# A change to a kernel

A Trainium2 kernel in raw Bass. Each change is traced through the code before it is run; then its result is given, and at the end why.

## The inputs

From the reference program:

~~~python
D_MODEL = 1024
BATCH = 1
SEQ = 128
DEPTH = 2
DEC_BATCH = 1
DEC_SEQ = 256
PAST_LEN = 128
GRID_W = 64
D_CONV = 512
CONV_WIDTH = 31
N_HEADS_B = 4
HEAD_DIM_B = 64
D_ATTN = N_HEADS_B * 2 * HEAD_DIM_B
D_IN_EVEN = 2 * D_CONV + 3 * D_ATTN
D_MIX_OUT = D_CONV + D_ATTN
N_FOURIER_GROUPS = 4
N_EXPERT_GROUPS = 4
EXPERTS_PER_GROUP = 4
N_EXPERTS = N_EXPERT_GROUPS * EXPERTS_PER_GROUP
TOP_K_IN_GROUP = 2
D_EXPERT = 512
ROPE_BASE = 10000.0
Q_BLOCK = 128
N_ATTN_LAYERS = (DEPTH + 1) // 2
N_FOURIER_LAYERS = DEPTH // 2
EPS = 1e-6
kernel_name = 'hybrid_diffusion_conv_diffattn_fnet_hmoe_step'
~~~

The reference program's inputs, by name, type and shape:

~~~text
x_prompt: float32 [1, 128, 1024]
x_sample: float32 [1, 256, 1024]
cache_k: float32 [1, 1, 128, 4, 128]
cache_v: float32 [1, 1, 128, 4, 128]
c: float32 [1, 1024]
c_ctx: float32 [1024]
w_mod: float32 [2, 1024, 6144]
b_mod: float32 [2, 6144]
norm1_g: float32 [2, 1024]
norm2_g: float32 [2, 1024]
w_in_even: float32 [1, 1024, 2560]
conv_w: float32 [1, 31, 512]
conv_b: float32 [1, 512]
conv_ln_g: float32 [1, 512]
conv_ln_b: float32 [1, 512]
lambda_q1: float32 [1, 64]
lambda_k1: float32 [1, 64]
lambda_q2: float32 [1, 64]
lambda_k2: float32 [1, 64]
subln_g: float32 [1, 128]
w_out_even: float32 [1, 1024, 1024]
w_fnet: float32 [1, 1024, 1024]
w_router_group: float32 [2, 1024, 4]
b_router_group: float32 [2, 4]
w_router_expert: float32 [2, 1024, 16]
b_router_expert: float32 [2, 16]
w_gate_exp: float32 [2, 16, 1024, 512]
w_up_exp: float32 [2, 16, 1024, 512]
w_down_exp: float32 [2, 16, 512, 1024]
final_norm_g: float32 [1024]
~~~

## The kernel

This version passes the check below. Parts that the changes do not touch are left out, as marked.

~~~python
import numpy as np
import concourse.bass as bass
from concourse import mybir
from contextlib import ExitStack
D = 1024
TOK = 384
TB = 3
NE = 16
SLOTS = 2 * TOK
F = 512
UNIT = 2048
RAW, SPL = 6, 3
# ... lines 13 to 18 left out
BIG = 100000.0
CAP = 96
GROUPS = 3
# ... lines 22 to 42 left out
C_ID, C_TRI, C_ONE = 0, 128, 256
# ... lines 44 to 47 left out
C_HALF = 620
C_SC = 636
# ... lines 50 to 56 stand in the diff
    c = np.zeros((128, C_ALL), np.float32)
    p = np.arange(128)
# ... lines 59 to 64 left out
        for half, pos in enumerate((j // 64, j % 64)):
# ... lines 66 to 71 left out
    for b in range(4):
        c[:, C_EP + 17 * b:C_EP + 17 * b + 16] = (CAP * b + p)[:, None]
        c[:, C_EP + 17 * b + 16] = BIG
        c[:, C_P + b] = p + CAP * b
# ... lines 76 to 81 stand in the diff
        c[:, C_SEL + i] = p % 32 == i
# ... lines 83 to 98 left out
def build(nc, x_prompt, x_sample, cache_k, cache_v, c, c_ctx, w_mod, b_mod, norm1_g, norm2_g, w_in_even,
# ... lines 100 to 103 left out
    f32, f32r, i32 = mybir.dt.float32, mybir.dt.float32r, mybir.dt.int32
    ACT, ALU, AX = mybir.ActivationFunctionType, mybir.AluOpType, mybir.AxisListType
    ds = bass.ds
    ctx = ExitStack()
    with ctx:
        def sem(name):
            return ctx.enter_context(nc.semaphore(name))
        at = [16512]
        def place(name, words, dt=f32, shape=None, over=None):
            off = over if over is not None else at[0]
            if over is None:
                at[0] += -(-4 * words // 32) * 32
            return nc.alloc_sbuf_tensor_at(name, [128] + list(shape or [words]), dt, offset=off)
# ... lines 117 to 123 left out
        o_th, o_tl = at[0], at[0] + 12 * D
# ... lines 125 to 134 left out
        par = place("par", 6 * D, f32, [3, 2, D])
        mrt = place("mrt", 768, f32, [3, 256], over=o_par + 16 * D)
        bz = place("bz", 1024, f32, [4, 256], over=o_par + 20 * D)
# ... lines 138 to 143 left out
        o_s = at[0]
# ... lines 145 to 151 left out
        xg = place("xg", 1024, over=o_s)
        xg1 = place("xg1", 1024, over=o_h)
        sg = place("sg", 512, over=o_s + 4096)
        hid = place("hid", 512, over=o_s + 6144)
        yrow = place("yrow", 1024, over=o_s + 8192)
        yT = place("yT", 3 * D, f32, [8, TOK], over=o_s + 4096)
        lgT = place("lgT", TOK, over=o_s + 16896)
# ... lines 159 to 165 stand in the diff
        hTo = place("hTo", 512, f32, [4, 128], over=o_s + 16384)
        P = place("P", 3072, f32, [2, 2, 768], over=o_s)
        dftt = place("dftt", 2304, over=o_s + 12288)
        assert o_s + 12288 + 9216 <= end_s
        cst = place("cst", C_N)
# ... lines 171 to 188 left out
        lams = place("lams", 8)
        sub = place("sub", 128)
        wr = place("wr", 160, f32, [8, 20])
        brt = place("brt", 40, f32, [2, 20])
# ... lines 193 to 198 stand in the diff
        mxi = place("mxi", 8, i32)
        assert at[0] <= 229344, at[0]
        ps = ctx.enter_context(nc.psum_tensor("ps", [128, 8, 512], f32))
        ident = cst[:, C_ID:C_ID + 128]
        modd = nc.dram_tensor("modd", [4, 2, 3, D], f32).ap()
        def quads(t, row):
            return t[row::32, :]
        modx = nc.dram_tensor("modx", [3, 2, 3 * D], f32).ap()
# ... lines 207 to 218 stand in the diff
        s_hf, s_hfa, s_mh, s_ml = sem("first_h"), sem("first_h_act"), sem("first_hi"), sem("first_lo")
        s_gate, s_plain, s_pev = sem("gates_in"), sem("plain_used"), sem("plain_evac")
        s_mxs, s_mset, s_mdone = [sem(f"products_stored{i}") for i in range(2)], sem("set_in"), sem("set_done")
        s_sq, s_rstd, s_h = sem("sq_sum"), sem("rstd"), sem("h_ready")
# ... lines 223 to 233 stand in the diff
        s_yo, s_y = sem("proj_added"), sem("y_ready")
# ... lines 235 to 242 left out
        s_xsc, s_xtp, s_xT = sem("x_scattered"), sem("x_picked"), sem("x_T")
        s_xg = [sem(f"x_gathered{i}") for i in range(2)]
        s_sg, s_hid, s_hT = sem("silu_gate"), sem("hidden"), sem("hid_T")
# ... lines 246 to 251 stand in the diff
        s_dch, s_pch, s_ach = sem("dve_chain"), sem("pool_chain"), sem("act_chain")
        OV = [{n: sem(f"ov{l}_{n}") for n in ("g", "i", "u", "tp", "xt", "sg", "hid", "htp", "ht", "y", "st")}
# ... lines 254 to 257 left out
        hid_ps = ps[:, 2:5, 0:256].rearrange("p s (g n) -> p s g n", g=2)
# ... lines 259 to 264 stand in the diff
        block = ctx.enter_context(nc.Block())
        @block.sync
        def _(sp):
# ... lines 268 to 281 left out
            def load(r, src, k=None):
                if r >= RAW:
                    sp.wait_ge(*freed(r - RAW))
                dst = raw[:, r % RAW, :]
# ... lines 286 to 296 left out
            def overflow_loads(l):
                O = OV[l]
# ... lines 299 to 355 left out
        def hold(pool, signal, value):
            pool.wait_ge(signal, value)
            pool.sem_inc(s_hold, 1)
        def overflow_pool(pool, l):
            O = OV[l]
            pool.wait_ge(s_mx, l + 1)
            cnt = pool.value_load(mxi[0:1, 0:1], min_val=0, max_val=TOK)
            with pool.If(cnt > CAP):
                for b in (1, 2, 3):
                    with pool.Fori(0, NE) as e:
                        n0 = NE * (b - 1)
                        hold(pool, O["i"], e + (17 * (b - 1) + 1))
                        pool.indirect_dma_start(
                            out=xg[0:CAP, :], out_offset=None, in_=xs,
                            in_offset=bass.IndirectOffsetOnAxis(ap=gix[0:CAP, 0:1], axis=0),
                            bounds_check=SLOTS - 1, oob_is_err=False).then_inc(O["g"], 16)
# ... lines 372 to 379 stand in the diff
            def link(ins):
                n[0] += 1
                ins.then_inc(s_pch, 1)
                pool.wait_ge(s_pch, n[0])
# ... lines 384 to 391 stand in the diff
                for c in range(3):
                    pool.dma_start(quads(bz[:, c, :], i), b_mod[0, D * c:D * c + D].rearrange("(j n) -> j n", j=4)).then_inc(s_bmod, 16)
                pool.dma_start(quads(bz[:, 3, :], i), norm1_g[0].rearrange("(j n) -> j n", j=4)).then_inc(s_bmod, 16)
            nc.gpsimd.memset(zpad[:], 0.0).then_inc(s_zp, 1)
            def load_par(m):
                for cond in range(2):
                    pool.dma_start(par[:, 0:2, cond, :], modd[m, cond, 0:2, :].partition_broadcast(128)).then_inc(s_par, 16)
            def load_gate(m):
                pool.dma_start(par[:, 2, :, :], modd[m, :, 2, :].partition_broadcast(128)).then_inc(s_gate, 16)
# ... lines 401 to 420 left out
            for l in range(2):
# ... lines 422 to 424 left out
                if l == 0:
                    pool.wait_ge(s_plain, 7)
                    for i, v in enumerate((lambda_q1, lambda_k1, lambda_q2, lambda_k2)):
                        pool.dma_start(lamv[:, i, :], v[0].partition_broadcast(128)).then_inc(s_yin, 16)
                    pool.dma_start(lnb[:, 0, :], conv_ln_g[0].partition_broadcast(128)).then_inc(s_yin, 16)
                    pool.dma_start(lnb[:, 1, :], conv_ln_b[0].partition_broadcast(128)).then_inc(s_yin, 16)
                    pool.dma_start(sub[:], subln_g[0].partition_broadcast(128)).then_inc(s_yin, 16)
                    for m in range(2):
                        pool.dma_start(brt[:, m, 0:4], b_router_group[m].partition_broadcast(128)).then_inc(s_yin, 16)
                        pool.dma_start(brt[:, m, 4:20], b_router_expert[m].partition_broadcast(128)).then_inc(s_yin, 16)
# ... lines 435 to 440 stand in the diff
                            if tap > 1:
# ... lines 442 to 493 left out
                for t in range(TB):
                    for k in range(2):
                        pool.indirect_dma_start(
                            out=xs, out_offset=bass.IndirectOffsetOnAxis(ap=di[:, 3 * k + t:3 * k + t + 1], axis=0),
                            in_=h[:, t, :], in_offset=None, bounds_check=SLOTS - 1, oob_is_err=False).then_inc(s_xsc, 16)
                def gather(e):
                    for s in range(GROUPS):
                        pool.indirect_dma_start(
                            out=xg3[e % 2][:, s, :], out_offset=None, in_=xs4,
                            in_offset=bass.IndirectOffsetOnAxis(ap=stab[:, 16 * s + e:16 * s + e + 1], axis=0),
                            bounds_check=4 * SLOTS - 1, oob_is_err=False).then_inc(s_xg[e % 2], 16)
                def scatter(e):
                    pool.wait_ge(s_yev, NE * l + e + 1)
                    for s in range(GROUPS):
                        pool.indirect_dma_start(
                            out=ysl4, out_offset=bass.IndirectOffsetOnAxis(ap=stab[:, 16 * s + e:16 * s + e + 1], axis=0),
                            in_=yrow3[:, s, :], in_offset=None, bounds_check=4 * SLOTS - 1, oob_is_err=False).then_inc(s_ysc, 16)
                pool.wait_ge(s_zp, l + 2)
                pool.wait_ge(s_mx, l + 1)
                pool.wait_ge(s_xsc, 96 * (l + 1))
# ... lines 514 to 536 stand in the diff
                else:
                    pool.dma_start(par[:, 0, 0, :], final_norm_g.partition_broadcast(128)).then_inc(s_par, 16)
                if l == 0:
                    pool.wait_ge(s_gu, 1)
# ... lines 541 to 548 left out
        def _(pe):
            def mm(out, a, b, start, stop):
                return nc.tensor.matmul(out, a, b, start=start, stop=stop)
# ... lines 552 to 560 left out
            def plain(q, bank):
                r, kp = plain_ring(q), q % 4
                pe.wait_ge(s_raw[r % RAW], 16 * (r // RAW + 1))
                if q == 16:
                    pe.wait_ge(s_mrow, 3)
                if kp == 0 and q >= 20:
                    pe.wait_ge(s_pev, q // 4 - 4)
                w = raw[:, r % RAW, :].rearrange("p (k n) -> p k n", k=2)
                for k in range(2):
                    for j in range(4):
                        last = mm(ps[32 * j:32 * j + 32, bank, 0:256], cS[:, 2 * kp + k, :], w[:, k, 256 * j:256 * j + 256],
                                  kp + k == 0, kp + k == 4)
                last.then_inc(s_plain, 1)
# ... lines 574 to 583 left out
            def project(g0, l):
# ... lines 585 to 633 left out
                for t in range(TB):
                    last = mm(ps[:, 6, 20 * t:20 * t + 20], lgT[:, 128 * t:128 * t + 128], cst[:, C_SEL:C_SEL + 20], True, True)
                last.then_inc(s_lg, 1)
            pe.wait_ge(s_sil, 1)
            for q in range(4):
                plain(q, 6)
            pe.wait_ge(s_cst, 16)
# ... lines 641 to 651 stand in the diff
            for c in range(2):
# ... lines 653 to 657 left out
            for l in range(2):
                if l == 0:
# ... lines 660 to 687 left out
                    for q in range(8, 12):
                        plain(q, 7)
                    for i in range(4):
# ... lines 691 to 697 stand in the diff
                        if j == 3:
# ... lines 699 to 794 left out
                tri, one = cst[:, C_TRI:C_TRI + 128], cst[:, C_ONE:C_ONE + 128]
                sel = rt[:, 320:368]
# ... lines 797 to 799 left out
                def count(n, i, by):
                    return n if i is None else i * (2 * by) + n
# ... lines 802 to 834 left out
                def expert(e, i=None):
                    pe.wait_ge(s_xT, count(NE * l + e + 1, i, 1))
                    if e or l:
                        pe.wait_ge(s_hid, count(NE * l + e, i, 1))
                    into_hidden(e, 0, i)
                    into_hidden(e, 1, i)
                    if e:
                        pe.wait_ge(s_hT, count(NE * l + e, i, 1))
                        if e > 1 or l:
                            pe.wait_ge(s_yev, count(NE * l + e - 1, i, 1))
                        out_of_hidden(e - 1, 0, i)
                        out_of_hidden(e - 1, 1, i)
# ... lines 847 to 858 left out
                O = OV[l]
                pe.wait_ge(s_mx, l + 1)
                cnt = pe.value_load(mxi[0:1, 0:1], min_val=0, max_val=TOK)
                with pe.If(cnt > CAP):
                    for b in (1, 2, 3):
                        with pe.Fori(0, NE) as e:
# ... lines 865 to 871 left out
                            for u in range(6):
                                if u == 4:
                                    pe.wait_ge(O["hid"], e + (n0 + 1))
# ... lines 875 to 877 left out
                                    last.then_inc(O["htp"], 1)
                                    pe.wait_ge(O["ht"], e + (n0 + 1))
                                pe.wait_ge(O["w"][u % 2], e * 48 + 16 * (3 * n0 + u // 2 + 1))
                                if u < 4:
                                    w = wov[:, u % 2, :].rearrange("p (k n) -> p k n", k=4)
                                    for k in range(4):
                                        kk = 4 * (u % 2) + k
                                        last = mm(ps[0:CAP, 2 + u // 2, :], xTo[:, kk, 0:CAP], w[:, k, :], kk == 0, kk == 7)
                                else:
                                    w = wov[:, u % 2, :].rearrange("p (k n) -> p k n", k=2)
                                    for k in range(2):
                                        kk = 2 * (u - 4) + k
# ... lines 890 to 900 stand in the diff
            cnt = act.value_load(mxi[0:1, 0:1], min_val=0, max_val=TOK)
            with act.If(cnt > CAP):
                for b in (1, 2, 3):
                    with act.Fori(0, NE) as e:
                        n0 = NE * (b - 1)
                        act.wait_ge(O["tp"], e + (n0 + 1))
                        for j in range(2):
                            last = nc.scalar.activation(xTo[:, 4 * j:4 * j + 4, 0:CAP],
                                                        ps[:, j, :].rearrange("p (k n) -> p k n", k=4)[:, :, 0:CAP], ACT.Copy)
                        last.then_inc(O["xt"], 1)
                        act.wait_ge(O["u"], e * 6 + (6 * n0 + 4))
                        nc.scalar.activation(sg[0:CAP, :], ps[0:CAP, 2, :], ACT.Silu).then_inc(O["sg"], 1)
                        act.wait_ge(O["htp"], e + (n0 + 1))
                        nc.scalar.activation(hTo[:, :, 0:CAP], ps[:, 4, :].rearrange("p (k n) -> p k n", k=4)[:, :, 0:CAP],
# ... lines 915 to 921 stand in the diff
                n = 16 * (ring(g) // RAW + 1)
                act.wait_ge(s_raw[ring(g) % RAW], n if i is None else i * 16 + n)
                if WF <= g < WF + SPL:
                    act.wait_ge(s_dn, 2 * NE)
                elif g >= SPL:
                    act.wait_ge(s_unit, g - SPL + 1 if i is None else i * 6 + (g - SPL + 1))
                nc.scalar.activation(H[:, g % SPL, :], raw[:, ring(g) % RAW, :], ACT.Copy).then_inc(s_hi, 1)
            def squares(added=None):
                for t in range(TB):
                    if added is not None:
                        act.wait_ge(s_gu, added + t + 1)
                    nc.scalar.activation(h[:, t, :], y[:, t, :], ACT.Square, accum_out=small[:, t:t + 1]).then_inc(s_sq, 1)
            def t_hi(r):
                for t in range(TB):
                    act.wait_ge(s_tp, 3 * r + t + 1)
                    for b in range(2):
                        nc.scalar.activation(hTh[:, 4 * b:4 * b + 4, 128 * t:128 * t + 128],
                                             ps[:, 2 * t + b, :].rearrange("p (k n) -> p k n", k=4), ACT.Copy).then_inc(s_th, 1)
            def f_hi(q):
                act.wait_ge(s_s2, q + 1)
                for oc in range(2):
                    nc.scalar.activation(hTh[:, 2 * q + oc, :], ps[:, 4 + 2 * (q % 2) + oc, 0:TOK], ACT.Copy).then_inc(s_fh, 1)
            act.dma_start(cT[:, 0, :], c_ctx.rearrange("(p k) -> p k", p=128)).then_inc(s_cT, 16)
            act.dma_start(cT[:, 1, :], c[0].rearrange("(p k) -> p k", p=128)).then_inc(s_cT, 16)
            act.dma_start(cst[:], consts[:, 0:C_N]).then_inc(s_cst, 16)
# ... lines 947 to 950 left out
            act.wait_ge(s_cz, 1)
# ... lines 952 to 958 stand in the diff
                if ci >= 2:
                    act.wait_ge(s_mxs[ci % 2], 32 * (ci // 2))
                nc.scalar.activation(mrow2[:, ci % 2, :], ps[:, bank, 0:256], ACT.Copy).then_inc(s_pev, 1)
                act.wait_ge(s_pev, ci + 1)
                for cond in range(2):
                    act.dma_start(modx[ci // 3, cond, D * (ci % 3):D * (ci % 3) + D].rearrange("(j n) -> j n", j=4),
                                  quads(mrow2[:, ci % 2, :], cond)).then_inc(s_mxs[ci % 2], 16)
            def count(n, i, by):
                return n if i is None else i * (2 * by) + n
            for l in range(2):
# ... lines 969 to 978 left out
                if l == 0:
# ... lines 980 to 997 left out
                    def sigmoid_out(j, b):
# ... lines 999 to 1001 left out
                        nc.scalar.activation(sig[:], ps[:, b:b + 2, 0:TOK], ACT.Sigmoid).then_inc(s_sig, 1)
                    def qkv_out(j, b, dst):
                        act.wait_ge(s_unit, WIN + j + 1)
                        nc.scalar.activation(dst, ps[:, b:b + 3, 0:256], ACT.Copy).then_inc(s_qkv, 1)
                    def products(t0, t1):
                        for tap in range(t0, t1):
                            src = zpad[:, 0, tap:tap + CL]
                            if tap:
                                if tap > 2:
# ... lines 1011 to 1017 stand in the diff
                    sigmoid_out(0, 6)
# ... lines 1019 to 1034 left out
                    qkv_out(7, 4, h[:, :, 768:1024])
# ... lines 1036 to 1042 stand in the diff
                        act.wait_ge(s_atp, j + 1)
                        nc.scalar.activation(dst, ps[:, j, :].rearrange("p (k n) -> p k n", k=4), ACT.Copy,
# ... lines 1045 to 1055 left out
                    for u in range(12):
# ... lines 1057 to 1071 left out
                        dst = cat[:, t, 512 + 128 * hd:640 + 128 * hd]
# ... lines 1073 to 1088 left out
                        chunk_out(j)
# ... lines 1090 to 1097 stand in the diff
                        act.wait_ge(s_s1, q + 1)
                        for jj in range(2):
                            nc.scalar.activation(
                                P[:, q % 2, jj, :].rearrange("p (s n) -> p s n", s=2)[:, :, 128:384],
                                ps[:, 2 * jj + 1, :].rearrange("p (s n) -> p s n", s=2), ACT.Copy).then_inc(s_Pa, 1)
# ... lines 1103 to 1109 left out
                nc.scalar.activation(lgT[:], ps[:, 7, 0:TOK], ACT.Copy).then_inc(s_lgc, 1)
                act.wait_ge(s_rg, 2 * l + 1)
                nc.scalar.activation(rt[:, 72:84], rt[:, 60:72], ACT.Exp).then_inc(s_re, 1)
                act.wait_ge(s_rg, 2 * l + 2)
                nc.scalar.activation(rt[:, 303:306], rt[:, 300:303], ACT.Exp).then_inc(s_re, 1)
                def silu_gate(e, i=None):
                    act.wait_ge(s_pair, count(2 * (NE * l + e + 1), i, 2))
                    if e or l:
                        act.wait_ge(s_hid, count(NE * l + e, i, 1))
# ... lines 1119 to 1127 stand in the diff
                        y_rows(e - 1, i)
                act.wait_ge(s_xtp, l + 1)
                for b in range(2):
                    last = nc.scalar.activation(
                        xT[:, 0, :, 128 * b:128 * b + 128].rearrange("p s (k n) -> p k s n", k=4),
# ... lines 1133 to 1139 stand in the diff
                    expert(3, i)
                expert(14)
                expert(15)
# ... lines 1143 to 1145 left out
            for t in range(TB):
                act.wait_ge(s_h, 12 + t + 1)
                dst = y_prompt[0] if t == 0 else y_sample[0, 128 * (t - 1):128 * t, :]
                act.dma_start(dst, h[:, t, :]).then_inc(s_out, 16)
            act.wait_ge(s_out, 48)
        def route(dve, link, l):
# ... lines 1152 to 1164 left out
            ml, d, oh1, sel, oh2, ml2, pos, t16 = (v(132, 16), v(180, 16), v(228, 16), v(320, 16), v(368, 16), v(416, 16),
                                                  v(464, 16), v(512, 16))
            m1, m2 = rt[:, 276:279], rt[:, 279:282]
            dm, r, w1, w2, rp = rt[:, 300:303], rt[:, 303:306], rt[:, 306:309], rt[:, 309:312], rt[:, 312:315]
            df, gt, mx = rt[:, 560:566], rt[:, 640:708], rt[:, 708:709]
# ... lines 1170 to 1191 left out
            V.tensor_tensor(sel, oh1, oh2, ALU.add).then_inc(s_sel, 1)
# ... lines 1193 to 1200 left out
            cnt, c01, tot, rank = v(512, 16), rt[:, 416:432], rt[:, 432:448], rt[:, 568:571].unsqueeze(2)
            link(V.tensor_copy(cnt, ps[:, 7, 48:96].rearrange("p (t w) -> p t w", t=3)))
            link(V.tensor_copy(pos, ps[:, 7, 0:48].rearrange("p (t w) -> p t w", t=3)))
            link(V.tensor_tensor(c01, cnt[:, 0, :], cnt[:, 1, :], ALU.add))
# ... lines 1205 to 1210 stand in the diff
            link(V.memset(rt[:, 592:640], 0.0))
            sums = [rt[:, 592:616], rt[:, 616:640]]
            link(V.tensor_tensor(tot, c01, cnt[:, 2, :], ALU.add))
            link(V.tensor_copy(sums[0][:, 8:24], tot))
            for i, k in enumerate((1, 2, 4, 8)):
                a, b = sums[i % 2], sums[1 - i % 2]
                link(V.tensor_tensor(b[:, 8:24], a[:, 8:24], a[:, 8 - k:24 - k], ALU.add))
            off = sums[1][:, 8:24]
# ... lines 1219 to 1223 left out
            V.tensor_copy(di[:, 0:6], df).then_inc(s_route, 1)
# ... lines 1225 to 1230 left out
            link(V.tensor_tensor(gtab[:, 0:68], gt, cst[:, C_EP:C_EP + 68], ALU.add))
            for s in range(GROUPS):
                link(V.tensor_scalar(gt[:, 0:16], tot, cst[:, C_ET + s:C_ET + s + 1], 4 * BIG, ALU.is_le, ALU.mult))
                link(V.tensor_scalar(gt[:, 16:32], off, 4.0, cst[:, C_ES + s:C_ES + s + 1], ALU.mult, ALU.add))
                link(V.tensor_tensor(stab[:, 16 * s:16 * s + 16], gt[:, 0:16], gt[:, 16:32], ALU.add))
# ... lines 1236 to 1241 stand in the diff
            def link(ins):
                n[0] += 1
                ins.then_inc(s_dch, 1)
                dve.wait_ge(s_dch, n[0])
            def rest(g, i=None):
                dve.wait_ge(s_hi, g + 1 if i is None else i * 6 + (g + 1))
                nc.vector.tensor_tensor(L[:, g % SPL, :], raw[:, ring(g) % RAW, :], H[:, g % SPL, :].bitcast(f32),
                                        ALU.subtract).then_inc(s_lo, 1)
            def count(n, i, by):
                return n if i is None else i * (2 * by) + n
# ... lines 1252 to 1289 left out
            def project(g0):
# ... lines 1291 to 1303 left out
                for j in range(4):
# ... lines 1305 to 1320 left out
                    if j == 0:
                        dve.wait_ge(s_cbp, l + 1)
                        nc.vector.tensor_tensor(cb[:], ps[:, 3, 64:104].rearrange("p (c w) -> p c w", c=2),
                                                brt[:, l, :].unsqueeze(1).to_broadcast([128, 2, 20]), ALU.add).then_inc(s_cb, 1)
                    if j == 3:
                        last.then_inc(s_hj, 1)
                        nc.vector.memset(rt[:, 719:720], 0.0).then_inc(s_y, 1)
# ... lines 1328 to 1333 stand in the diff
                    dve.wait_ge(s_rstd, 1)
                    for t in range(TB):
# ... lines 1336 to 1371 left out
                    def glu(i, b):
                        dve.wait_ge(s_unit, WIN + 2 * i + 2)
                        dve.wait_ge(s_sig, i + 1)
                        for t0, t1, o in ((0, 128, PAD), (128, 384, ZS)):
# ... lines 1376 to 1382 stand in the diff
                    rest(WIN + 4)
# ... lines 1384 to 1389 left out
                        taps(ALONE + 7 * i, ALONE + 7 * i + 7)
# ... lines 1391 to 1397 stand in the diff
                        nk = 128 if u < 4 else 384
                        dve.wait_ge(s_sc, u + 1)
                        b = 2 * (u % 2)
                        nc.vector.tensor_reduce(out=small[:, 64 + 2 * u:66 + 2 * u], in_=ps[:, b:b + 2, 0:nk], axis=AX.X,
# ... lines 1402 to 1469 left out
                def x_transposed(e, i=None):
                    dve.wait_ge(s_xT, count(NE * l + e, i, 1))
                    dve.wait_ge(s_xg[e % 2], count(48 * ((NE // 2 - 1 + e % 2) * l + (e + 1) // 2), i, 24))
                    if e > 1 or l:
                        dve.wait_ge(s_pair, count(2 * (NE * l + e - 1), i, 2))
                    nc.vector.transpose(xT[:, e % 2, :, :].rearrange("p s (k n) -> p s k n", k=8),
                                        xg3[e % 2].rearrange("p s (n k) -> p s k n", k=8)).then_inc(s_xT, 1)
                def hidden(e, i=None):
                    dve.wait_ge(s_sg, count(NE * l + e + 1, i, 1))
                    if e or l:
                        dve.wait_ge(s_hT, count(NE * l + e, i, 1))
                    nc.vector.tensor_tensor(hid3, hid_ps[:, :, 1, :], sg3, ALU.mult).then_inc(s_hid, 1)
                    dve.wait_ge(s_hid, count(NE * l + e + 1, i, 1))
                    if e > 1 or l:
                        dve.wait_ge(s_dn, count(2 * (NE * l + e - 1), i, 2))
                    nc.vector.transpose(hT[:, e % 2, :, :].rearrange("p s (k n) -> p s k n", k=4),
                                        hid3.rearrange("p s (n k) -> p s k n", k=4)).then_inc(s_hT, 1)
                def expert(e, i=None):
                    if e + 1 < NE:
                        x_transposed(e + 1, i)
# ... lines 1490 to 1500 stand in the diff
                    for b in (1, 2, 3):
                        if b > 1:
                            dve.wait_ge(O["i"], 17 * (b - 1))
                        nc.vector.tensor_copy(gix[:, 0:1], gtab[:, 17 * b:17 * b + 1]).then_inc(O["i"], 1)
                        with dve.Fori(0, NE) as e:
                            dve.wait_ge(O["sg"], e + (NE * (b - 1) + 1))
# ... lines 1507 to 1521 stand in the diff
            for t in range(TB):
                dve.wait_ge(s_rstd, 4 + t + 1)
                nc.vector.scalar_tensor_tensor(out=h[:, t, :], in0=y[:, t, :], scalar=small[:, 3 + t:4 + t],
                                               in1=par[:, 0, 0, :], op0=ALU.mult, op1=ALU.mult).then_inc(s_h, 1)
# ... lines 1526 to 1549 left out
~~~

## The check

Each version is built for the chip and then run in the instruction-level simulator with its race detector on. The run must end, and the outputs must be finite and agree with the reference within bounds. A version can fail by a data race, a semaphore race, a deadlock, NaN or inf, wrong values, a read of memory that it has not written, or a refusal by the build. The simulator fills memory that was never written with NaN and refuses most reads of bytes that still belong to an earlier tile. The race detector takes semaphore waits and drains, with what follows from them, as order. Queue order serves between TensorE's matmuls and transposes, except in the row-tile case below; on another engine it does not order a compute instruction's write after an earlier compute instruction's read, whatever the distance. It also counts as data races, when nothing orders them, two engines on one PSUM bank and 32-partition quadrant, reads included; two matmuls from different row tiles of one tiling mode into one bank and quadrant; and two Pool instructions in which different Q7 cores both read or both write the same 16 partitions, the cores being counted from each operand's start partition. A wait on an engine's compute instruction covers its earlier compute instructions. Most reads of SBUF or PSUM bytes last written under another tensor's name are refused, padding included.

## Change 1, to the kernel above

~~~diff
--- before.py
+++ after.py
@@ -50,7 +50,9 @@
 C_SEL = 637
 C_ES = 657
 C_ET = 660
-C_N = 663
+C_EU = 663
+C_N = 666
+LATE = 2
 C_ALL = C_N + 128
 W_IN_ORDER = (2, 0, 3, 1, 4, 5, 6, 7, 8, 9)
 def constants():
@@ -76,6 +78,7 @@
     for s in range(GROUPS):
         c[:, C_ES + s] = 4 * (32 * s + p % 32) + p // 32
         c[:, C_ET + s] = 32 * s + p % 32
+        c[:, C_EU + s] = 32 * s + p % 32 + 1
     c[:, C_HALF:C_HALF + 16] = -0.5
     c[:, C_N:C_ALL] = 1 + p[None, :]
     for i in range(20):
@@ -159,7 +162,10 @@
         junk = place("junk", 768, f32, [3, 256], over=o_s + 18432)
         ga = place("ga", 1024, over=o_s + 12288)
         gb = place("gb", 1024, over=o_s + 16384)
-        pairs = [(ga, gb), (xg, yrow), (place("ga2", 1024, over=o_th), place("gb2", 1024, over=o_th + 4096))]
+        pairs = [(xg1[:], h[:, 1, :]), (h[:, 2, :], xg[:]), (ga[:], gb[:])]
+        yrow15 = place("yrow15", 768, f32, [3, 256], over=o_th + 9216)
+        share = place("share", LATE * GROUPS * TOK, f32, [LATE, GROUPS, TOK], over=o_tl)
+        wrow = place("wrow", 4 * TOK, f32, [4, TOK], over=o_s + 12288)
         oh = place("oh", 288, f32, [3, CAP], over=o_s + 12288)
         iota = place("iota", 128, over=o_s + 16384)
         xTo = place("xTo", 1024, f32, [8, 128], over=o_s + 12288)
@@ -193,6 +199,9 @@
         small = place("small", 160)
         rt = place("rt", 720)
         di = place("di", 8, i32)
+        die = place("die", 8, i32)
+        dio = place("dio", 8, i32)
+        wcol = place("wcol", 64, f32, [2, 32])
         gtab = place("gtab", 68, i32)
         stab = place("stab", 48, i32)
         gix = place("gix", 8, i32)
@@ -207,12 +216,13 @@
         xs = nc.dram_tensor("xs", [SLOTS, D], f32).ap()
         xs4 = xs.rearrange("r (j n) -> (r j) n", j=4)
         ysl = nc.dram_tensor("ysl", [SLOTS, D], f32).ap()
+        wcd = nc.dram_tensor("wcd", [2, 12, 128], f32).ap()
         ysl4 = ysl.rearrange("r (j n) -> (r j) n", j=4)
         s_raw = [sem(f"raw_loaded{i}") for i in range(RING)]
         s_hi, s_lo, s_unit = sem("unit_rounded"), sem("unit_split"), sem("unit_used")
         s_pair, s_dn = sem("gate_up_used"), sem("down_used")
         s_cst, s_small, s_yin, s_cT = sem("consts_in"), sem("small_in"), sem("y_in"), sem("cond_in")
-        s_bmod, s_zb = sem("bias_in"), sem("bias_zero")
+        s_bmod = sem("bias_in")
         s_sil, s_cz = sem("cond_silu"), sem("cond_zero")
         s_mrow, s_mst, s_par = sem("mod_row"), sem("gate_stored"), sem("par_in")
         s_yx, s_mtp, s_mcol = sem("x_in"), sem("mod_transposed"), sem("mod_columns")
@@ -223,11 +233,11 @@
         s_tp, s_th, s_tl = sem("transposed"), sem("t_hi"), sem("t_lo")
         s_sig, s_z, s_qkv = sem("sigmoid"), sem("glu"), sem("qkv_out")
         s_zp, s_rope = sem("pads_zero"), sem("rope")
-        s_cwt, s_cw = sem("taps_transposed"), sem("taps_ready")
+        s_cw = sem("taps_transposed_then_ready")
         s_cach, s_kv = sem("cache_in"), sem("kv_stored")
         s_atp, s_aT, s_sc, s_nm, s_p = sem("qk_transposed"), sem("qk_T"), sem("scores"), sem("neg_max"), sem("probs")
         s_w, s_wtp, s_wT, s_pv, s_o = sem("weights"), sem("w_transposed"), sem("w_T"), sem("pv"), sem("o_out")
-        s_lam, s_le, s_rso, s_on = sem("lam_dots"), sem("lam_exp"), sem("o_rstd"), sem("o_normed")
+        s_lam, s_rso, s_on = sem("lam_dots_then_exps"), sem("o_rstd"), sem("o_normed")
         s_tap, s_prod, s_ptap = sem("taps_added"), sem("tap_products"), sem("tap_products_added")
         s_conv, s_ztp, s_zv, s_rsz, s_zn, s_zs = (sem("conv_done"), sem("z_transposed"), sem("z_var"), sem("z_rstd"),
                                                  sem("z_normed"), sem("z_silu"))
@@ -246,6 +256,7 @@
         s_yev, s_ysc = sem("y_evac"), sem("y_scattered")
         s_iota, s_oh = sem("slots_in"), sem("slots_of_tokens")
         s_ga, s_gu = [sem(f"pair_gathered{t}") for t in range(TB)], sem("pair_used")
+        s_wcol, s_wrow, s_oc = sem("late_columns_then_pairs_zero"), sem("late_rows"), sem("late_added")
         s_dft, s_s1, s_Pa, s_Pd, s_s2 = sem("dft_in"), sem("dft_stage1"), sem("P_act"), sem("P_dve"), sem("dft_stage2")
         s_fh, s_fl = sem("f_hi"), sem("f_lo")
         s_out, s_hold = sem("out_stored"), sem("pool_held")
@@ -259,6 +270,7 @@
         sg3 = sg[:, 0:384].rearrange("p (s n) -> p s n", s=GROUPS)
         hid3 = hid[:, 0:384].rearrange("p (s n) -> p s n", s=GROUPS)
         yrow3 = yrow[:, 0:768].rearrange("p (s n) -> p s n", s=GROUPS)
+        late_ps = [ps[:, 0:4, 0:256], ps[:, 4:8, 256:512], ps[:, 0:4, 256:512]]
         xg3 = [t[:, 0:768].rearrange("p (s n) -> p s n", s=GROUPS) for t in (xg, xg1)]
         def expert_src(l, e, u):
             return wexp[u // 2][l, ds(e, 1), :, (u % 2) * UNIT:(u % 2 + 1) * UNIT].rearrange("a p n -> p (a n)")
@@ -372,8 +384,15 @@
                         hold(pool, O["y"], e * 2 + (2 * n0 + 2))
                         pool.indirect_dma_start(
                             out=ysl, out_offset=bass.IndirectOffsetOnAxis(ap=gix[0:CAP, 0:1], axis=0),
-                            in_=yrow[0:CAP, :], in_offset=None, bounds_check=SLOTS - 1, oob_is_err=False).then_inc(O["st"], 16)
+                            in_=h[0:CAP, 2, :], in_offset=None, bounds_check=SLOTS - 1, oob_is_err=False).then_inc(O["st"], 16)
                         hold(pool, O["st"], e * 16 + 16 * (n0 + 1))
+                for t in range(TB):
+                    hold(pool, O["i"], 51 + t + 1)
+                    for k, dst in enumerate(pairs[0]):
+                        pool.indirect_dma_start(
+                            out=dst, out_offset=None, in_=ysl,
+                            in_offset=bass.IndirectOffsetOnAxis(ap=dio[:, 3 * k + t:3 * k + t + 1], axis=0),
+                            bounds_check=SLOTS - 1, oob_is_err=False).then_inc(O["g"], 16)
         @block.gpsimd
         def _(pool):
             n = [0]
@@ -384,8 +403,7 @@
             def root(out, in_, tmp, scale, w, done):
                 link(nc.gpsimd.tensor_scalar(tmp, in_, scale, EPS, ALU.mult, ALU.add))
                 nc.gpsimd.tensor_tensor(out, tmp, cst[:, C_HALF:C_HALF + w], ALU.pow).then_inc(done, 1)
-            nc.gpsimd.memset(bz[:], 0.0).then_inc(s_zb, 1)
-            pool.wait_ge(s_zb, 1)
+            link(nc.gpsimd.memset(bz[:], 0.0))
             pool.dma_start(cwr[0:31, :], conv_w[0]).then_inc(s_small, 16)
             pool.dma_start(cwr[31:32, :], conv_b[0:1, :]).then_inc(s_small, 16)
             for i in range(2):
@@ -435,6 +453,8 @@
                     pool.wait_ge(s_h, 3)
                     pool.dma_start(ck[:], cache_k[0, 0].rearrange("s h e -> s (h e)")).then_inc(s_cach, 16)
                     pool.dma_start(cv[:], cache_v[0, 0].rearrange("s h e -> s (h e)")).then_inc(s_cach, 16)
+                    for i in range(2):
+                        pool.dma_start(ysl[TOK * i:TOK * i + TOK].rearrange("(t p) n -> p t n", p=128), y[:]).then_inc(s_cach, 16)
                     def taps(t0, t1):
                         for tap in range(t0, t1):
                             pool.wait_ge(s_prod, tap + 1)
@@ -514,23 +534,22 @@
                 pool.wait_ge(s_xtp, l + 1)
                 gather(1)
                 gather(2)
-                for e in range(1, NE):
+                for e in range(1, NE - LATE + 1):
                     if e + 2 < NE:
                         pool.wait_ge(s_xT, NE * l + e + 1)
                         gather(e + 2)
-                    if e == NE - 2 and l == 0:
+                    if e == NE - 4 and l == 0:
                         finish(2)
                     scatter(e - 1)
-                scatter(NE - 1)
-                pool.wait_ge(s_ysc, 768 * (l + 1))
-                overflow_pool(pool, l)
+                pool.wait_ge(s_ysc, 48 * (NE - LATE) * (l + 1))
+                pool.wait_ge(s_wcol, 2 * l + 2)
                 for t in range(TB):
                     for k, dst in enumerate(pairs[t]):
                         pool.indirect_dma_start(
-                            out=dst[:], out_offset=None, in_=ysl,
-                            in_offset=bass.IndirectOffsetOnAxis(ap=di[:, 3 * k + t:3 * k + t + 1], axis=0),
+                            out=dst, out_offset=None, in_=ysl,
+                            in_offset=bass.IndirectOffsetOnAxis(ap=die[:, 3 * k + t:3 * k + t + 1], axis=0),
                             bounds_check=SLOTS - 1, oob_is_err=False).then_inc(s_ga[t], 16)
-                pool.wait_ge(s_dn, 2 * NE * (l + 1))
+                overflow_pool(pool, l)
                 if l == 0:
                     pool.wait_ge(s_mdone, 32)
                     load_par(2)
@@ -641,11 +660,11 @@
             pe.wait_ge(s_small, 32)
             for i in range(4):
                 last = nc.tensor.transpose(ps[:, 5, 32 * i:32 * i + 32], cwr[0:32, 128 * i:128 * i + 128], cst[0:32, 0:32])
-            last.then_inc(s_cwt, 1)
+            last.then_inc(s_cw, 1)
             for t in range(TB):
                 pe.wait_ge(s_h, t + 1)
                 if t == 2:
-                    pe.wait_ge(s_cw, 1)
+                    pe.wait_ge(s_cw, 2)
                 transposed(h, 0, t)
                 plain(4 + t, 7)
             plain(7, 7)
@@ -691,7 +710,7 @@
                         pe.wait_ge(s_qkv, i + 1)
                         qkv_unit(6 + i, 4 * (i % 2))
                     pe.wait_ge(s_qkv, 6)
-                    pe.wait_ge(s_cach, 32)
+                    pe.wait_ge(s_cach, 64)
                     srcs = [h[:, 0, 512:1024], h[:, 0, 0:512], ck[:, :], h[:, 1, 512:1024], h[:, 2, 512:1024],
                             h[:, 1, 0:512], h[:, 2, 0:512]]
                     for j, src in enumerate(srcs):
@@ -890,11 +909,27 @@
                                         for o in range(2):
                                             last = mm(ps[0:CAP, 5 + o, :], hTo[:, kk, 0:CAP], w[:, k, 512 * o:512 * o + 512], kk == 0, kk == 3)
                                 last.then_inc(O["u"], 1)
+                    pe.wait_ge(O["y"], 6 * NE)
+                def late(t, e):
+                    rows = (yrow3, yrow15)[e]
+                    for s in range(GROUPS):
+                        for j in range(4):
+                            g = slice(32 * j, 32 * j + 32)
+                            last = mm(late_ps[t][:, j, :], share[g, e, s, 128 * t:128 * t + 128], rows[g, s, :],
+                                      e + s == 0, e + s == LATE + GROUPS - 2)
+                    return last
+                late(0, 0)
+                pe.wait_ge(s_yev, NE * (l + 1))
+                late(0, 1).then_inc(s_oc, 1)
+                late(1, 0)
+                late(1, 1).then_inc(s_oc, 1)
+                pe.wait_ge(s_gu, 3 * l + 1)
+                late(2, 0)
+                late(2, 1).then_inc(s_oc, 1)
                 if l == 0:
-                    for t in range(TB):
-                        pe.wait_ge(s_ga[t], 32)
+                    pe.wait_ge(s_gu, 2)
                     for q in range(40, 48):
-                        plain(q, q // 44)
+                        plain(q, 4 + q // 44)
         def overflow_act(act, l):
             O = OV[l]
             act.wait_ge(s_mx, l + 1)
@@ -915,7 +950,7 @@
                                              ACT.Copy).then_inc(O["ht"], 1)
                         act.wait_ge(O["u"], e * 6 + (6 * n0 + 6))
                         for o in range(2):
-                            nc.scalar.activation(yrow[0:CAP, 512 * o:512 * o + 512], ps[0:CAP, 5 + o, :], ACT.Copy).then_inc(O["y"], 1)
+                            nc.scalar.activation(h[0:CAP, 2, 512 * o:512 * o + 512], ps[0:CAP, 5 + o, :], ACT.Copy).then_inc(O["y"], 1)
         @block.scalar
         def _(act):
             def split(g, i=None):
@@ -952,7 +987,7 @@
             nc.scalar.activation(cS[:, :, 0:2].rearrange("p k c -> p c k"), cT[:], ACT.Silu).then_inc(s_sil, 1)
             act.wait_ge(s_yx, 32)
             squares()
-            act.wait_ge(s_cwt, 1)
+            act.wait_ge(s_cw, 1)
             nc.scalar.activation(cw[:].rearrange("p a b -> p (a b)"), ps[:, 5, 0:128], ACT.Copy).then_inc(s_cw, 1)
             def rows(ci, bank):
                 act.wait_ge(s_plain, 4 * ci + 16)
@@ -1011,7 +1046,7 @@
                                     act.wait_ge(s_ptap, tap - 2)
                                 ins = nc.scalar.activation(prod[:, tap % 2, :], src, ACT.Copy, scale=cw[:, 0, tap:tap + 1])
                             else:
-                                act.wait_ge(s_cw, 1)
+                                act.wait_ge(s_cw, 2)
                                 act.wait_ge(s_z, 2)
                                 ins = nc.scalar.activation(conv[:, 0, :], src, ACT.Identity, bias=cw[:, 0, 31:32], scale=cw[:, 0, 0:1])
                             ins.then_inc(s_prod, 1)
@@ -1036,7 +1071,7 @@
                     qkv_out(8, 0, vt[:, :, 0:256])
                     qkv_out(9, 4, vt[:, :, 256:512])
                     act.wait_ge(s_lam, 1)
-                    nc.scalar.activation(lams[:, 2:4], lams[:, 0:2], ACT.Exp).then_inc(s_le, 1)
+                    nc.scalar.activation(lams[:, 2:4], lams[:, 0:2], ACT.Exp).then_inc(s_lam, 1)
                     dsts = [kT[:, :, 0:128], qT[:, :, 0:128], kT[:, :, 128:256], kT[:, :, 256:384], kT[:, :, 384:512],
                             qT[:, :, 128:256], qT[:, :, 256:384]]
                     for j, dst in enumerate(dsts):
@@ -1090,8 +1125,8 @@
                 else:
                     router_in(1)
                     squares(0)
-                    rows(7, 0)
-                    rows(8, 1)
+                    rows(7, 4)
+                    rows(8, 5)
                     for j in range(SPL):
                         split(WF + j)
                     for q in range(4):
@@ -1119,9 +1154,9 @@
                     nc.scalar.activation(sg3, hid_ps[:, :, 0, :], ACT.Silu).then_inc(s_sg, 1)
                 def y_rows(e, i=None):
                     act.wait_ge(s_dn, count(2 * (NE * l + e + 1), i, 2))
-                    if e or l:
-                        act.wait_ge(s_ysc, count(48 * (NE * l + e), i, 48))
-                    nc.scalar.activation(yrow3, ps[:, 5:8, 0:256], ACT.Copy).then_inc(s_yev, 1)
+                    if (e or l) and e + 1 < NE:
+                        act.wait_ge(s_ysc, count(48 * ((NE - LATE) * l + e), i, 48))
+                    nc.scalar.activation(yrow15[:] if e + 1 == NE else yrow3, ps[:, 5:8, 0:256], ACT.Copy).then_inc(s_yev, 1)
                 def expert(e, i=None):
                     silu_gate(e, i)
                     if e:
@@ -1133,7 +1168,12 @@
                         ps[:, b, :].rearrange("p (k n) -> p k n", k=4)[:, :, 0:CAP].rearrange("p k (s n) -> p k s n", s=GROUPS), ACT.Copy)
                 last.then_inc(s_xT, 1)
                 expert(0)
+                act.wait_ge(s_wcol, 2 * l + 1)
+                for a in range(4):
+                    act.dma_start(wcd[l, :, 32 * a:32 * a + 32], wcol[32 * a:32 * a + 12, 1, :]).then_inc(s_wrow, 16)
                 expert(1)
+                act.wait_ge(s_wrow, 80 * l + 64)
+                act.dma_start(wrow[:], wcd[l].rearrange("(q t) p -> q (t p)", q=4).partition_broadcast(128)).then_inc(s_wrow, 16)
                 with act.Fori(0, 6) as i:
                     nc.scalar.activation(small[:, 159:160], cst[:, C_ONE:C_ONE + 1], ACT.Silu).then_inc(s_ach, 1)
                     expert(2, i)
@@ -1205,6 +1245,9 @@
             link(V.tensor_tensor(pos[:, 1, :], pos[:, 1, :], cnt[:, 0, :], ALU.add))
             link(V.tensor_tensor(pos[:, 2, :], pos[:, 2, :], c01, ALU.add))
             link(V.scalar_tensor_tensor(out=rank, in0=pos[:, :, 0:1], scalar=1.0, in1=sel[:, :, 0:1], op0=ALU.add, op1=ALU.mult))
+            col = wcol[:, 0, 0:12].rearrange("p (q t) -> p t q", q=4)
+            link(V.scalar_tensor_tensor(out=col[:, :, 0:2], in0=pos[:, :, NE - LATE:NE], scalar=1.0, in1=sel[:, :, NE - LATE:NE],
+                                        op0=ALU.add, op1=ALU.mult))
             dve.wait_ge(s_iota, 16 * (l + 1))
             V.tensor_tensor(oh[:], iota[:, 0:CAP].unsqueeze(1).to_broadcast([128, 3, CAP]), rank.to_broadcast([128, 3, CAP]),
                             ALU.is_equal).then_inc(s_oh, 1)
@@ -1236,6 +1279,22 @@
             link(V.tensor_reduce(out=mx, in_=tot, axis=AX.X, op=ALU.max))
             V.tensor_copy(mxi[:, 0:1], mx).then_inc(s_mx, 1)
             dve.wait_ge(s_mx, l + 1)
+            place_in, over, early = rt[:, 0:6], rt[:, 6:12], rt[:, 12:18]
+            for k, one in enumerate((oh1, oh2)):
+                link(V.tensor_tensor(t16, one, off.unsqueeze(1).to_broadcast([128, 3, 16]), ALU.mult))
+                link(V.tensor_reduce(out=place_in[:, 3 * k:3 * k + 3], in_=t16, axis=AX.X, op=ALU.add))
+            link(V.tensor_tensor(place_in, df, place_in, ALU.subtract))
+            link(V.tensor_scalar(over, place_in, float(CAP), BIG, ALU.is_lt, ALU.mult))
+            V.tensor_tensor(dio[:, 0:6], over, df, ALU.add)
+            link(V.tensor_scalar(early, place_in, float(CAP), BIG, ALU.is_ge, ALU.mult))
+            link(V.tensor_tensor(early, early, df, ALU.add))
+            link(V.tensor_scalar(over, df, off[:, NE - LATE:NE - LATE + 1], BIG, ALU.is_ge, ALU.mult))
+            V.tensor_tensor(die[:, 0:6], early, over, ALU.add)
+            share1, share2 = rt[:, 18:24].rearrange("p (t e) -> p t e", t=3), rt[:, 24:30].rearrange("p (t e) -> p t e", t=3)
+            link(V.tensor_tensor(share1, oh1[:, :, NE - LATE:NE], w1.unsqueeze(2).to_broadcast([128, 3, LATE]), ALU.mult))
+            link(V.tensor_tensor(share2, oh2[:, :, NE - LATE:NE], w2.unsqueeze(2).to_broadcast([128, 3, LATE]), ALU.mult))
+            link(V.tensor_tensor(col[:, :, 2:4], share1, share2, ALU.add))
+            V.transpose(wcol[:, 1, :], wcol[:, 0, :]).then_inc(s_wcol, 1)
         @block.vector
         def _(dve):
             n = [0]
@@ -1328,6 +1387,7 @@
                     if j == 0:
                         rest(g0 + SPL)
             nc.vector.memset(cS[:], 0.0).then_inc(s_cz, 1)
+            nc.vector.memset(wcol[:], 0.0)
             for l in range(2):
                 if l == 0:
                     dve.wait_ge(s_yx, 32)
@@ -1376,7 +1436,7 @@
                             nc.vector.tensor_tensor(zpad[:, 2 * i:2 * i + 2, o:o + t1 - t0], ps[:, b:b + 2, t0:t1], sig[:, :, t0:t1],
                                                     ALU.mult).then_inc(s_z, 1)
                     dve.wait_ge(s_zp, 1)
-                    dve.wait_ge(s_cw, 1)
+                    dve.wait_ge(s_cw, 2)
                     rest(WIN + 3)
                     glu(0, 0)
                     taps(0, 2)
@@ -1391,7 +1451,7 @@
                     dve.wait_ge(s_plain, 12)
                     nc.vector.tensor_tensor(mrt[:, 2, :], ps[:, 7, 0:256], bz[:, 2, :], ALU.add).then_inc(s_mrow, 1)
                     taps(ALONE + 28, FIRST)
-                    dve.wait_ge(s_le, 1)
+                    dve.wait_ge(s_lam, 2)
                     link(nc.vector.tensor_tensor(lams[:, 4:5], lams[:, 3:4], lams[:, 2:3], ALU.subtract))
                     link(nc.vector.tensor_scalar(lams[:, 5:6], lams[:, 4:5], -0.2, None, ALU.add))
                     def neg_max(u):
@@ -1490,11 +1550,31 @@
                     hidden(e, i)
                 expert(0)
                 expert(1)
+                dve.wait_ge(s_wrow, 80 * (l + 1))
+                for e in range(LATE):
+                    for s in range(GROUPS):
+                        nc.vector.scalar_tensor_tensor(out=share[:, e, s, :], in0=wrow[:, e, :], scalar=cst[:, C_EU + s:C_EU + s + 1],
+                                                       in1=wrow[:, LATE + e, :], op0=ALU.is_equal, op1=ALU.mult)
+                nc.vector.memset(h[:, 1:3, :], 0.0)
                 with dve.Fori(0, 6) as i:
                     expert(2, i)
                     expert(3, i)
-                expert(14)
-                expert(15)
+                x_transposed(15)
+                dve.wait_ge(s_xT, NE * l + 16)
+                for t in (xg1, xg, ga, gb):
+                    last = nc.vector.memset(t[:], 0.0)
+                last.then_inc(s_wcol, 1)
+                hidden(14)
+                hidden(15)
+                dve.wait_ge(s_gate, 32 * (l + 1))
+                for t in range(TB):
+                    dve.wait_ge(s_ga[t], 32 * (l + 1))
+                    first, second = pairs[t]
+                    link(nc.vector.tensor_scalar(first, first, rt[:, 306 + t:307 + t], None, ALU.mult))
+                    link(nc.vector.scalar_tensor_tensor(out=second, in0=second, scalar=rt[:, 309 + t:310 + t], in1=first,
+                                                        op0=ALU.mult, op1=ALU.add))
+                    link(nc.vector.tensor_tensor(second, second, par[:, 2, min(t, 1), :], ALU.mult))
+                    link(nc.vector.tensor_tensor(y[:, t, :], y[:, t, :], second, ALU.add))
                 O = OV[l]
                 cnt = dve.value_load(mxi[0:1, 0:1], min_val=0, max_val=TOK)
                 with dve.If(cnt > CAP):
@@ -1507,15 +1587,25 @@
                             nc.vector.tensor_tensor(hid[0:CAP, :], ps[0:CAP, 3, :], sg[0:CAP, :], ALU.mult).then_inc(O["hid"], 1)
                             dve.wait_ge(O["st"], e * 16 + 16 * (NE * (b - 1) + 1))
                             nc.vector.tensor_copy(gix[:, 0:1], gtab[:, ds(e + (17 * b + 1), 1)]).then_inc(O["i"], 1)
-                dve.wait_ge(s_gate, 32 * (l + 1))
+                    first, second = pairs[0]
+                    for t in range(TB):
+                        nc.vector.memset(first, 0.0)
+                        nc.vector.memset(second, 0.0).then_inc(O["i"], 1)
+                        dve.wait_ge(O["g"], 48 * NE + 32 * (t + 1))
+                        nc.vector.tensor_scalar(first, first, rt[:, 306 + t:307 + t], None, ALU.mult).then_inc(O["hid"], 1)
+                        dve.wait_ge(O["hid"], 3 * NE + 4 * t + 1)
+                        nc.vector.scalar_tensor_tensor(out=second, in0=second, scalar=rt[:, 309 + t:310 + t], in1=first,
+                                                       op0=ALU.mult, op1=ALU.add).then_inc(O["hid"], 1)
+                        dve.wait_ge(O["hid"], 3 * NE + 4 * t + 2)
+                        nc.vector.tensor_tensor(second, second, par[:, 2, min(t, 1), :], ALU.mult).then_inc(O["hid"], 1)
+                        dve.wait_ge(O["hid"], 3 * NE + 4 * t + 3)
+                        nc.vector.tensor_tensor(y[:, t, :], y[:, t, :], second, ALU.add).then_inc(O["hid"], 1)
+                        dve.wait_ge(O["hid"], 3 * NE + 4 * t + 4)
                 for t in range(TB):
-                    dve.wait_ge(s_ga[t], 32 * (l + 1))
-                    ga, gb = pairs[t]
-                    link(nc.vector.tensor_scalar(ga[:], ga[:], rt[:, 306 + t:307 + t], None, ALU.mult))
-                    link(nc.vector.scalar_tensor_tensor(out=gb[:], in0=gb[:], scalar=rt[:, 309 + t:310 + t], in1=ga[:],
-                                                        op0=ALU.mult, op1=ALU.add))
-                    link(nc.vector.tensor_tensor(gb[:], gb[:], par[:, 2, min(t, 1), :], ALU.mult))
-                    nc.vector.tensor_tensor(y[:, t, :], y[:, t, :], gb[:], ALU.add).then_inc(s_gu, 1)
+                    dve.wait_ge(s_oc, 3 * l + t + 1)
+                    rows = h[:, t, :].rearrange("p (j n) -> p j n", j=4)
+                    link(nc.vector.tensor_tensor(rows, late_ps[t], par[:, 2, min(t, 1), :].rearrange("p (j n) -> p j n", j=4), ALU.mult))
+                    nc.vector.tensor_tensor(y[:, t, :], y[:, t, :], h[:, t, :], ALU.add).then_inc(s_gu, 1)
                 dve.wait_ge(s_gu, 3 * l + 3)
                 nc.vector.memset(rt[:, 719:720], 0.0).then_inc(s_y, 1)
             dve.wait_ge(s_par, 112)
~~~

### Trace

1. The hunks in order.
- Constants: `C_EU` at columns 663..665, `C_N` 666, `LATE = 2`.
- Layout: new `pairs`; `yrow15` over `o_th + 9216`, `share` over `o_tl`, `wrow` over `o_s + 12288`; `die`, `dio`, `wcol` appended.
- DRAM `wcd`. Semaphores: `s_zb` dropped, `s_cwt` merged into `s_cw`, `s_le` into `s_lam`; `s_wcol`, `s_wrow`, `s_oc` added.
- `late_ps`: banks 0..3 and 4..7.
- Overflow on Pool, ACT, DVE: `yrow` becomes `h[:, 2]`, extra gathers.
- Pool: `link` on the `bz` memset; `ysl` filled from `y` on `s_cach`; scatters 0..13; gathers by `die`.
- PE: `s_cw`, `s_cach` 64, `late` matmuls, `plain` into banks 4 and 5.
- ACT: `rows(7, 4)`, `rows(8, 5)`, `y_rows`, DMAs through `wcd`.
- `route`: `col`, `dio`, `die`, `share1`, `share2`, transpose of `wcol`.
- DVE: `wcol` memset, `share`, memsets of the pairs, new combination into `y`.

2. Merged semaphores. `s_cw`: PE gives 1, ACT waits for 1 and gives 2, consumers wait for 2. The second increment follows `act.wait_ge(s_cw, 1)`, so each value has one source. `s_lam` has the same form: DVE 1, `Exp` 2, `dve.wait_ge(s_lam, 2)`. `s_cach`: four DMAs of 16, and PE waits for the full 64. The `s_kv` path is left out.

3. Counts. `s_ysc`: `range(1, 15)` scatters experts 0..13, 14 × 48 = 672 per layer, equal to `48 * (NE - LATE)`. `y_rows(14)` waits for 672(l+1), `y_rows(15)` writes another tile and skips it. Gathers: e = 13 gives `gather(15)`, e = 14 none. `s_wrow`: four DMAs make 64, one more makes 80; waits 80l+64 and 80(l+1) agree. `s_wcol`: transpose 2l+1, memset 2l+2. `s_oc`: three per layer. PE waits for `s_gu` 3l+1 before `late(2)`; DVE gives it after `s_oc` 3l+1, which PE has already given. No cycle here.

4. Does the `wcol` memset precede its first writer in order? `nc.vector.memset(wcol[:], 0.0)` carries no increment. The check says a wait on an engine's compute instruction covers its earlier compute instructions, and `link` on `lams[:, 4:5]` comes between it and `route`. Columns 12..31 are thus written before the transpose reads them. In layer 1, `col` is rewritten after many links; `wcol[:, 1]` is rewritten after `dve.wait_ge(s_wrow, 80)`, which follows the reading DMAs. Closed.

5. `die` and `dio` are written without `link`. `V.tensor_tensor(dio[:, 0:6], over, df, ALU.add)` reads `over`; the next write of `over` comes after two links, which cover it. `die` reads `early` and `over` at `rt[:, 6:18]`; the next writes go to 18..30. Pool reads `die` after `s_wcol` 2l+2, a later DVE instruction. Ordered.

6. Does `rt[:, 0:30]` or `t16` still have a reader? `t16` is `v(512, 16)`, the same as `cnt`, read last by linked instructions. ACT reads `rt[:, 60:72]` and `rt[:, 300:303]`, outside the range. `w1`, `w2` are written in omitted lines.

7. The `wcd` round trip. The DVE transpose works in 32×32 blocks, so partition 32a+c holds column c for tokens 32a..32a+31. `col` uses "(q t)" with column 3q+t, and `wcd[l]` is read as "(q t) p -> q (t p)". Row q of `wrow` holds 384 tokens: q 0, 1 rank+1, q 2, 3 weight. The layouts agree.

8. `wrow` covers `o_s + 12288` to +18432: over, among others, `oh`, `iota`, `lgT`, `ga`, `gb`. Its DMA follows `act.wait_ge(s_xtp, l + 1)` and `expert(1)`; PE's use of `oh` precedes `s_xtp` by name, though the lines are omitted. DVE's read of `iota` produced `oh`. Later `ga`, `gb` memsets follow `dve.wait_ge(s_hid, ...)` in the loop, which covers the `share` instructions. `wrow` stops at the start of `junk`.

9. `share` is 2304 words over `o_tl`, inside 12 KiB. `yrow15` is 3072 bytes at `o_th + 9216`, ending at `o_tl`. Where `xT` and `hT` lie is omitted. `share` is built after `dve.wait_ge(s_hT/s_hid)` of expert 1, after projections that read `hTl`. PE reads it after waits on DVE's `s_hT`.

10. `nc.vector.memset(h[:, 1:3, :], 0.0)`: the scatter from `h` ended before `gather` (`s_xsc` 96(l+1)), and DVE waited on `s_xg`. `xg1` lies over `o_h`, that is `h[:, 0]`, disjoint. Memsets of `xg1`, `xg` follow `dve.wait_ge(s_xT, NE * l + 16)`, covering both transposes. `xg` ends at `o_s + 4096`, where `sg` starts. Skipped gather rows therefore stay zero, written under the right names.

11. The DVE order near the end: `x_transposed(15)`, `hidden(14)`, `hidden(15)` is the old content with memsets inserted. Pool's gathers need all scatters up to 13, which need `y_rows(13)`, reached without DVE's later work. No hang.

12. `late(0, 0)` reads `yrow3` written by `y_rows(14)` with no wait printed beside it. `out_of_hidden(15)` in the omitted lines 847 to 858 overwrites banks 5..7, which `y_rows(14)` reads, so by the pattern in `expert` a wait on `s_yev` 16l+15 stands there; it is not printed. Banks 2, 3 hold `hid_ps`; `out_of_hidden(15)` waits on `s_hT`, after `hidden(15)` read them. `late(1)` writes banks 4..7 after `s_yev` 16(l+1). `late(2)` writes banks 0..3 after `s_gu` 3l+1, after DVE read `late_ps[0]`. DVE reads banks 4..7 while PE writes 0..3. `plain` in banks 4, 5 waits for `s_gu` 2.

13. Row tiles in `late`. Operands start at partition 32j with K = 32, so each j is a row tile, and it writes bank j of the group. Every bank sees one row tile within a group, and bank j (0..3) has tile j in both groups 0 and 2. The Trainium skill, "PSUM — Partial Sum Buffer", forbids different row tiles in one bank at once; that does not occur here.

14. Accumulation flags. Per bank, six matmuls (e, s). `start` is `e + s == 0`, true once. `stop` is `e + s == 3`, true only for e = 1, s = 2, since e = 0 reaches 2. Start clears the bank's bits once, the rest add. `late(2)` starts in bank halves already consumed. Values: `share` row p selects rank+1 = 32s + p%32 + 1, `rows[g, s]` holds quarter j of that slot; the output quarter j matches `rows` "(j n)".

15. Values of `die`: slots with place ≥ 96 or `df` ≥ `off[14]` are pushed out of bounds; late experts come through `share`, overflow through `dio`. Each pair is counted once. With 768 picks over 16 experts the overflow branch is probably not entered. If it is, `O["g"]` 768 + 32(t+1) and `O["hid"]` 48 + 4t + n agree.

16. The final loop writes `h[:, t]`. `h[:, 0]` shares bytes with `xg1`, `h[:, 1]` and `h[:, 2]` are pairs; all earlier uses were linked. The removed `pool.wait_ge(s_dn, ...)` before `load_par(2)` is replaced by `overflow_pool` after `s_wcol`; rows 0:2 of `par` only, and the gate row is row 2. `ysl` is filled from `y` after `s_h` 3; later writes of `y` follow PE's wait on `s_cach` 64. Space grows by 12 + 64 + 256 bytes; the total cannot be formed.

17. Weighing. No printed line gives a fault. The riskiest access is `late(0, 0)` reading `yrow3` and writing banks 0..3, closed by PE's waits for `out_of_hidden(15)`; next, `share` against the unseen placement of `xT` and `hT`. The forecast is a pass, with a data race as the second possibility.

Verdict before the run: it passes the check (chance of passing: 57 in 100).

### Result

The version passed the check. It also gave the right result on a Trainium2 chip.

## Why change 1 passed

A near version failed with a data race:

~~~text
PsumBankConflict: PSUM bank conflict (core 0): PE WRITE(ps) and the earlier DVE READ(ps) both use PSUM bank 4, partitions 0-31, and nothing orders them: the earlier instruction is DVE instruction #416 and engine PE is only synchronized with DVE instructions through #415.
Prior Instruction I-8464 : DVE TensorTensor wait:S[late_added]>=2 out=[dt.float32@h_54_set+1024:[[3072, 128], [1, 1024]]] in=[dt.float32@ps_set+2304:[[4096, 128], [512, 4], [1, 256]], dt.float32@par_64_set+5120:[[6144, 128], [1, 1024]]] op=AluOpType.mult  update:S[dve_chain]++1
[cut]
~~~

From that version to this one:

~~~diff
--- before.py
+++ after.py
@@ -928,4 +928,5 @@
                 late(2, 1).then_inc(s_oc, 1)
                 if l == 0:
+                    pe.wait_ge(s_gu, 2)
                     for q in range(40, 48):
                         plain(q, 4 + q // 44)
~~~

The tightest place is the end of layer 0, where `plain(q, 4 + q // 44)` writes banks 4 and 5 while DVE drains the `late` results. `late_ps[1]` is `ps[:, 4:8, 256:512]`, and `plain` writes columns 0:256 of the same banks. Disjoint columns do not help: the Trainium skill, "PSUM — Partial Sum Buffer", says two engines on one bank and quadrant collide even at different addresses, and the check counts it as a race. Message and page agree.

`pe.wait_ge(s_gu, 2)` closes it. The second `s_gu` increment comes from the addition into `y[:, 1, :]`, which follows the linked multiplication that reads `late_ps[1]`.

The near version lacks that wait. Its message names I-8464, waiting on `late_added` ≥ 2 and reading `ps` at 2304 = 4 × 512 + 256, which is `late_ps[1]`. PE is synchronized only through DVE #415, which fits the addition for t = 0 reached by `pe.wait_ge(s_gu, 3 * l + 1)`; the read is #416. The PE write's own line is cut from the message; it is likely the first matmul of `plain(40, 4)`, on partitions 0 to 31.

Before the change these `plain` calls used banks 0 and 1 and DVE's closing loop read no PSUM. Whether either run entered the overflow branch is not shown.

The trace in hindsight. Step 12 decided it: "`plain` in banks 4, 5 waits for `s_gu` 2". Step 17 did not rank that access among the riskiest, though the near version fails there.

Step 16 is false in "12 + 64 + 256 bytes": `place` rounds to 32 bytes, so `cst` goes from 2656 to 2688, and the growth is 32 + 64 + 256 = 352.

Step 14 is false in "`late(2)` starts in bank halves already consumed": `late_ps[2]` is columns 256:512 of banks 0 to 3, the other halves; it is the `late(0)` halves, columns 0:256, that DVE has already read. Step 12 names only banks 2 and 3 for `hid_ps`, which is `ps[:, 2:5, 0:256]` and so also has bank 4.

Steps 6, 8, 9, 10 and 12 (the `s_yev` wait before `late(0, 0)`) rested on left-out lines; step 15 guessed that the overflow branch is skipped. The pass settles the order for `late(0, 0)`, `wrow` and `share` on the path taken. It does not settle the overflow branch.

To carry over. When a change moves matmuls to other PSUM banks or packs new results into half a bank, list every engine that reads each bank, whatever its columns. Check that PE waits for the increment that follows the last such read, not the one before it.
